# A change to a kernel

A Trainium2 kernel in raw Bass. Each change is traced through the code before it is run; then its result is given, and at the end why.

## The inputs

From the reference program:

~~~python
D_MODEL = 1024
BATCH = 1
SEQ = 512
DEPTH = 2
GRID_W = 64
CTX_LEN = 256
CONV_W = 512
CONV_K = 31
CONV_GROUPS = 8
RWKV_W = D_MODEL - CONV_W
HEAD = 64
N_HEADS = RWKV_W // HEAD
DECAY_RANK = 64
ICLR_RANK = 64
GATE_RANK = 160
SHIFT_K = 3
CONV_IN = 2 * CONV_W
RWKV_IN = 3 * RWKV_W + DECAY_RANK + ICLR_RANK + GATE_RANK
IN_COLS = CONV_IN + RWKV_IN
D_FF = -(-8 * D_MODEL // (3 * 256)) * 256
RMS_EPS = 1e-6
LN_EPS = 1e-5
GN_EPS = 64e-5
DECAY_SCALE = 0.606531
DEPTH_2 = 1
HEAD_DIM = 64
GQA_HEADS = 8
GQA_KV_HEADS = 2
GQA_GROUP = GQA_HEADS // GQA_KV_HEADS
DIFF_HEADS = 4
DIFF_V_DIM = 2 * HEAD_DIM
MIX_WIDTH = GQA_HEADS * HEAD_DIM + DIFF_HEADS * DIFF_V_DIM
A_Q_COLS = GQA_HEADS * HEAD_DIM
A_KV_COLS = GQA_KV_HEADS * HEAD_DIM
B_QK_COLS = DIFF_HEADS * 2 * HEAD_DIM
B_V_COLS = DIFF_HEADS * DIFF_V_DIM
QKV_COLS = A_Q_COLS + 2 * A_KV_COLS + 2 * B_QK_COLS + B_V_COLS
Q_BLOCK = 128
ROPE_THETA = 10000.0
N_EXPERTS = 32
TOP_K = 4
D_FF_2 = D_MODEL
SWIGLU_LIMIT = 7.0
def setup_inputs(seed=0):
    out = dict(first_inputs(seed))
    for name, value in second_inputs(seed + 1).items():
        if name != "x":
            out[name + "_2"] = value
    return out
def setup_inputs(seed=0):
    import zlib
    import numpy as np
    out = dict(_drawn_inputs(seed))
    spreads = {}
    factors = {'norm1_g': 3.325,
     'norm2_g': 4.054,
     'conv_b': 4.714,
     'cnorm_g': 6.199,
     'cnorm_b': 6.209,
     'decay_up': 3.767,
     'gn_g': 7.01,
     'gn_b': 6.611,
     'g_attn_2': 4.298,
     'gqa_q_norm_2': 8.0,
     'gqa_k_norm_2': 8.0,
     'diff_lambda_2': 2.799,
     'diff_subln_2': 3.944,
     'b_router_2': 17.981,
     'b_in_2': 8.0,
     'b_out_2': 25.687,
     'g_ffn_2': 2.785}
    for name, (base, spread) in spreads.items():
        noise = np.random.default_rng([zlib.crc32(name.encode()), seed]).standard_normal(out[name].shape)
        drawn = base * np.exp(spread * noise) if base else spread * noise
        out[name] = __import__('jax').numpy.asarray(drawn.astype(out[name].dtype))
    for name, factor in factors.items():
        out[name] = (out[name] * factor).astype(out[name].dtype)
    return out
~~~

## The kernel

This version passes the check below. Parts that the changes do not touch are left out, as marked.

~~~python
import numpy as np
from contextlib import ExitStack, contextmanager
import concourse.bass as bass
from concourse import mybir
F32 = mybir.dt.float32
U32, I32, F32R = mybir.dt.uint32, mybir.dt.int32, mybir.dt.float32r
ALU = mybir.AluOpType
ACT = mybir.ActivationFunctionType
AX_X = mybir.AxisListType.X
P = 128
DM = 1024
KT = DM // P
SEQ, CTX = 512, 256
# ... lines 14 to 16 left out
W = XO + SEQ
TAPS = 31
PADW = GAP + W + GAP
FT = 22
RING = 4
SLOT = 2048
# ... lines 23 to 25 left out
LEVELS = (2, 4, 8, 16, 32)
KEYS = CTX + SEQ
TK, TQ = KEYS // P, SEQ // P
# ... lines 29 to 34 stand in the diff
EPS, LN_EPS, GN_EPS = 1e-6, 1e-5, 64e-5
LAMBDA_INIT = 0.8 - 0.6 * float(np.exp(0.0))
LAYER_VECS = [("ada_b", 48), ("norm1", 8), ("norm2", 8), ("k_k", 4), ("k_a", 4), ("r_k", 4), ("gn_g", 4),
              ("gn_b", 4), ("conv_b", 4), ("cn_g", 4), ("cn_b", 4), ("conv_w", 4 * TAPS), ("shift_w", 48)]
VECS = [(f"{n}{l}", c) for l in range(2) for n, c in LAYER_VECS] + [
    ("final1", 8), ("ada_b2", 48), ("norm12", 8), ("norm22", 8), ("q_norm", 1), ("k_norm", 1), ("subln", 1),
    ("final2", 8), ("cond0", 16), ("cond1", 16)]
# ... lines 42 to 49 stand in the diff
NC2 = sum(c for _, c in CON2)
NV = sum(c for _, c in VECS)
CONSTS = [("ident", 128), ("mean_dm", 128), ("head_mean", 128), ("head_sum", 128), ("scan", 512),
          ("tri", 4 * C), ("level", 2 * len(LEVELS) * C), ("level1", 2 * C), ("id64", C), ("quarters", 2)]
COFF = {}
for _n, _c in CONSTS:
    COFF[_n] = (sum(c for _, c in COFF.values()), _c)
NC = sum(c for _, c in CONSTS)
# ... lines 58 to 64 left out
def input_steps(layer):
    n, turn = 0, None
    for slot in range(12):
# ... lines 68 to 70 left out
        if turn:
            yield "turn", turn, None
            turn = None
        for i in range(2 * slot, 2 * slot + 2):
            yield "mod", mod_groups(layer)[i // 4], i % 4
        if i % 4 == 3:
            turn = mod_groups(layer)[i // 4]
    yield "turn", turn, None
EARLY_TAPS = 20
CONV_ORDER = conv_order()
class Counts:
    def __init__(self):
        self.seen, self.turn, self.per = {}, None, {}
    def value(self, sem, n):
        return n if self.turn is None else self.turn * self.per[sem] + n
    def next(self, sem, more=1):
        self.seen[sem] = self.seen.get(sem, 0) + more
        return self.value(sem, self.seen[sem])
    def skip(self, sem, more=1):
        self.seen[sem] = self.seen.get(sem, 0) + more
    @contextmanager
    def loop(self, eng, loops, per):
        start = dict(self.seen)
        self.per = per
        if len(loops) == 1:
            with eng.Fori(0, loops[0]) as e:
                self.turn = e
                yield e, e
                self.turn = None
        else:
            with eng.Fori(0, loops[0]) as r:
                with eng.Fori(0, loops[1]) as e:
                    self.turn = r * loops[1] + e
                    yield self.turn, e
                    self.turn = None
        turns = int(np.prod(loops))
        for sem in set(self.seen) | set(per):
            n = self.seen.get(sem, 0) - start.get(sem, 0)
            assert n == per.get(sem, 0), (sem, n, per.get(sem, 0))
            self.seen[sem] = start.get(sem, 0) + n * turns
# ... lines 111 to 113 left out
        self.tile, self.last = 0, {}
# ... lines 115 to 121 left out
        self.last[j] = (owner, self.n[owner])
# ... lines 123 to 142 left out
class Chunk:
# ... lines 144 to 153 left out
    def count(self, name, g):
        _, o, n = self.plan[name, g]
# ... lines 156 to 158 left out
    for turns, first, last in ((CS, (0, CTX - C), (XO, XO + SEQ - C)), (XS, (XO, XO + SEQ - C), None)):
# ... lines 160 to 169 left out
def build(nc, ins, out):
    ctx = ExitStack()
    with ctx:
# ... lines 173 to 178 left out
        def sem(name):
            return ctx.enter_context(nc.semaphore(name))
        xt = sb("xt", KT * W).rearrange("p (k w) -> p k w", k=KT)
        ht, ht_low = (t.rearrange("p (k w) -> p k w", k=KT) for t in sb_split("ht", KT * W))
        ring, ring_low = (t.rearrange("p (s c) -> p s c", s=RING) for t in sb_split("ring", RING * SLOT))
# ... lines 184 to 189 left out
        ahead, ahead_parts = sb_split("ahead", 4 * 512)
        work, work_parts = sb_split("work", 12 * W + 4 * W + 4 * W + 4 * PADW + 4 * W + 4450)
# ... lines 192 to 208 left out
        at = [0]
        def carve(n):
            at[0] += n
            assert at[0] <= work.shape[1], at[0]
            return work[:, at[0] - n:at[0]]
        con2 = carve(NC2)
# ... lines 215 to 217 left out
        pt_buf = carve(2 * TK * SEQ).rearrange("p (b t q) -> p b t q", b=2, t=TK)
        sq_buf = work[:, at[0] - 2 * TK * SEQ:at[0] - 2 * TK * SEQ + 6 * KEYS].rearrange("p (k c) -> p k c", k=6)
        prob = carve(6 * KEYS).rearrange("p (b c) -> p b c", b=6)
        neg_max, row_sum, row_inv = carve(64), carve(64), carve(64)
        lam = sb("lam", 8)
        rope_tmp = carve(SEQ)
        row_2, cond_wide_2 = prob.rearrange("p b c -> p (b c)")[:, 0:2048].rearrange("p (b c) -> p b c", b=2), prob.rearrange(
            "p b c -> p (b c)")[:, 2048:2048 + KT * 32].rearrange("p (b k c) -> p b k c", b=1, k=KT)
# ... lines 226 to 238 stand in the diff
        idxf = carve(TQ * 8).rearrange("p (t c) -> p t c", t=TQ)
        expv, rank_j, place = (carve(TQ * TOPK).rearrange("p (t j) -> p t j", t=TQ) for _ in range(3))
        entry = carve(TQ * TOPK * 2).rearrange("p (t j c) -> p t j c", t=TQ, j=TOPK)
        esum, einv = carve(TQ), carve(TQ)
        table = carve(ROUNDS * NE * 2).rearrange("p (r e c) -> p r e c", r=ROUNDS, e=NE)
        flag = carve(4)
        out_buf = y_tok = htok
        htok_rows = nc.dram_tensor("htok_rows", (SEQ + P, DM), F32, kind="Internal").ap()
        sum_rows = nc.dram_tensor("sum_rows", (SEQ + P, DM), F32, kind="Internal").ap()
        places = nc.dram_tensor("places", (SEQ * NE, 2), F32, kind="Internal").ap()
        psum = ctx.enter_context(nc.psum_tensor("psum", [P, 8 * 512], F32))[:, :].rearrange("p (b c) -> p b c", b=8)
# ... lines 250 to 255 left out
        def C2(name):
            o, c = C2OFF[name]
            return con2[:, o:o + c]
        ident = Cn("ident")
# ... lines 260 to 263 left out
        slot_loaded = [sem(f"slot_loaded{i}") for i in range(RING)]
        slot_used = sem("slot_used")
        ready = {o: sem(f"product_ready_{o}") for o in ("dve", "act")}
        freed = {o: sem(f"product_read_{o}") for o in ("dve", "act")}
        dve_chain = sem("dve_chain")
# ... lines 269 to 313 left out
        htok_ready = sem("htok_ready")
        htok_out = sem("htok_out")
        bias_ready = sem("bias_ready")
        bias_out = sem("bias_out")
        places_ready = sem("places_ready")
        places_out = sem("places_out")
# ... lines 320 to 326 stand in the diff
        out_done = sem("out_done")
        y_ready = sem("y_ready")
        scattered = sem("scattered")
        sums_in = sem("sums_in")
        fin_sum = sem("fin_sum")
        glu_ready = sem("glu_ready")
        sig_ready = sem("sig_ready")
        act_ready = sem("act_ready")
# ... lines 335 to 342 left out
        fin_x = sem("fin_x")
        fin_tok = sem("fin_tok")
# ... lines 345 to 350 stand in the diff
            return t[..., 0:CTX]
        def parts(with_ctx):
# ... lines 353 to 400 left out
        def _(sp):
            sp.dma_start(vec, ins["vecs"]).then_inc(consts_in, 16)
            sp.dma_start(con, ins["consts"]).then_inc(consts_in, 16)
            stream = ins["stream"]
            n_slots = stream.shape[0]
            for s in range(RING):
                sp.dma_start(ring[:, s, :], stream[s]).then_inc(slot_loaded[s], 16)
                if s == 0:
                    for k in range(KT):
                        sp.dma_start(xs(xt[:, k, :]), ins["x_cm"][:, k, :]).then_inc(x_in, 16)
                        sp.dma_start(cs(xt[:, k, :]), ins["ctx_cm"][:, k, :]).then_inc(x_in, 16)
            with sp.Fori(1, n_slots // RING) as turn:
                for s in range(RING):
# ... lines 414 to 439 stand in the diff
            sp.reg_load(over, flag[0:1, 0:1].bitcast(mybir.dt.int32))
            with sp.If_eq(over, 1):
                for r in range(1, ROUNDS):
                    experts(r)
            for t in range(TQ):
                sp.wait_ge(fin_row, t + 1)
                sp.dma_start(out[0, P * t:P * t + P, :], out_buf[:, t, :]).then_inc(stored, 16)
            sp.wait_ge(stored, 16 * TQ)
        @block.gpsimd
        def _(pool):
            pool.dma_start(places, ins["no_places"]).then_inc(blank_in, 16)
            for rows in (htok_rows, sum_rows):
                pool.dma_start(rows[SEQ:SEQ + P, :], ins["blank"]).then_inc(blank_in, 16)
            pool.wait_ge(attention_free, 1)
# ... lines 454 to 459 stand in the diff
            pool.wait_ge(places_ready, 1)
            for t in range(TQ):
                for j in range(TOPK):
                    pool.indirect_dma_start(places, bass.IndirectOffsetOnAxis(ap=place[:, t, j:j + 1].bitcast(U32), axis=0),
                                            entry[:, t, j, :], None).then_inc(places_out, 16)
            pool.wait_ge(places_out, 16 * TQ * TOPK)
            pool.dma_start(table.rearrange("p r e c -> p r (e c)"), places.rearrange("(r p e) c -> p r (e c)", r=ROUNDS, p=P)
                           ).then_inc(table_in, 16)
            for t in range(TQ):
                pool.wait_ge(bias_ready, t + 1)
                pool.dma_start(sum_rows[P * t:P * t + P, :], y_bias[:, t, :]).then_inc(bias_out, 16)
# ... lines 471 to 474 left out
            def gather(n):
                if n:
                    pool.wait_ge(turned, n)
                pool.indirect_dma_start(x_tok, None, htok_rows, tokens_of(n)).then_inc(gathered, 16)
            def scatter(n):
                pool.wait_ge(y_ready, n + 1)
                if n:
                    pool.wait_ge(scattered, 16 * n)
                else:
                    pool.wait_ge(bias_out, 16 * TQ)
                pool.indirect_dma_start(sum_rows, tokens_of(n), y_sel, None, compute_op=ALU.add).then_inc(scattered, 16)
            def experts(r):
# ... lines 487 to 493 left out
                pool.wait_ge(scattered, 16 * (r + 1) * NE)
# ... lines 495 to 504 left out
        def _(pe):
            w = Counts()
            banks = Results()
            slot = [0]
            used_up = [0]
            row_filled = [0]
            def matmul(*args, **kwargs):
                mm = pe.matmul(*args, **kwargs)
                if used_up[0]:
                    mm.then_inc(slot_used, used_up[0])
                    used_up[0] = 0
                return mm
# ... lines 517 to 535 left out
            def mod_slot(wide):
                wt = take_slot().rearrange("p (k c) -> p k c", k=KT)
# ... lines 538 to 558 left out
            def input_projection(layer):
# ... lines 560 to 562 left out
                for step, n, h in input_steps(layer):
# ... lines 564 to 569 left out
                    if h == 0:
                        wt = take_slot().rearrange("p (k c) -> p k c", k=KT)
# ... lines 572 to 784 left out
            def qkv():
                pe.wait_ge(h_ready, w.next(h_ready, KT))
                pe.wait_ge(cond_spread, w.next(cond_spread))
                for n, cols in enumerate((256, 256, 128)):
                    wt = take_slot().rearrange("p (k c) -> p k c", k=KT)
# ... lines 790 to 799 left out
                for t in range(7):
                    wt = take_slot().rearrange("p (k c) -> p k c", k=KT)
# ... lines 802 to 814 left out
                for t in range(14):
# ... lines 816 to 820 left out
                    src = k_buf[:, t, CTX:KEYS] if t < 2 else q_buf[:, t - 2, :] if t < 10 else k_buf[:, t - 8, CTX:KEYS]
                    matmul(psum[:, 2 * j, :], C2("rot"), src, start=True, stop=True).then_inc(ready["dve"], 1)
            def attention():
                pe.wait_ge(roped, w.next(roped, 14))
                turned = {}
# ... lines 826 to 863 left out
            def routing():
# ... lines 865 to 904 left out
                    mm.then_inc(ready["act"], 1)
                used_up[0] += 1
# ... lines 907 to 975 stand in the diff
            output_projection_2()
# ... lines 977 to 983 stand in the diff
            pe.reg_load(over, flag[0:1, 0:1].bitcast(mybir.dt.int32))
            with pe.If_eq(over, 1):
# ... lines 986 to 988 left out
            for k in range(KT):
                for t in range(TQ):
                    mm = pe.transpose(psum[:, k, P * t:P * t + P], y_tok[:, t, P * k:P * k + P], ident)
# ... lines 992 to 1002 left out
        def _(dve):
            w = Counts()
            banks = Results()
            tt, ts, stt = dve.tensor_tensor, dve.tensor_scalar, dve.scalar_tensor_tensor
            def modulation(layer, q0, q1):
# ... lines 1008 to 1016 left out
                stt(g[:, h], m[:, 3 * h + 1], 1.0, norm_g, ALU.add, ALU.mult).then_inc(modulated, 1)
# ... lines 1018 to 1055 left out
            def conv_taps(layer, first, last):
                for i in range(first, last):
                    k, c, before = CONV_ORDER[i]
                    a = 0 if layer == 0 else XO
                    src, acc, wt = zp[:, c, k + a:k + W], scr[:, c, a:W], V(f"conv_w{layer}", c * TAPS + k)
# ... lines 1061 to 1067 left out
            def token_shift(layer, n):
# ... lines 1069 to 1071 left out
                dst = (rkv[:, n, :] if n < 12 else lo[:, n - 12, :])[0:rows]
                src = tmp[0:rows, n % 2, :]
# ... lines 1074 to 1132 left out
            def recurrence(layer):
# ... lines 1134 to 1139 left out
                low = Cn("level").bitcast(U32).rearrange("p (m h o c) -> p m h o c", m=len(LEVELS), h=2, o=1)
# ... lines 1141 to 1355 left out
            def norm_and_rope():
# ... lines 1357 to 1360 left out
                for t in range(6):
                    dve.wait_ge(gstd, w.next(gstd))
                    dst, a = (k_buf[:, t, :], 0) if t < 2 else (q_buf[:, t - 2, :], CTX)
                    stt(dst, dst, V("k_norm" if t < 2 else "q_norm"), sq_buf[:, t, a:KEYS], ALU.mult, ALU.mult).then_inc(qk_normed, 1)
                dve.wait_ge(qk_normed, w.next(qk_normed, 6))
                for t in range(14):
                    j = banks.pair("dve")
                    dve.wait_ge(ready["dve"], banks.n["dve"])
                    dst = k_buf[:, t, CTX:KEYS] if t < 2 else q_buf[:, t - 2, :] if t < 10 else k_buf[:, t - 8, CTX:KEYS]
# ... lines 1370 to 1422 left out
            def routing():
# ... lines 1424 to 1430 left out
                iota = C2("iota")
# ... lines 1432 to 1442 left out
                picks = idxf[:, :, 0:TOPK]
# ... lines 1444 to 1447 left out
                dve.tensor_reduce(picked, hot.rearrange("p t j e -> p t e j"), AX_X, ALU.add).then_inc(gates_ready, 1)
                dve.wait_ge(gates_ready, w.next(gates_ready))
                dve.wait_ge(top_exp, w.next(top_exp))
                dve.tensor_reduce(esum, expv, AX_X, ALU.add).then_inc(dve_chain, 1)
# ... lines 1452 to 1454 left out
                tt(expv, expv, einv.rearrange("p (t o) -> p t o", o=1).to_broadcast([P, TQ, TOPK]), ALU.mult).then_inc(dve_chain, 1)
# ... lines 1456 to 1459 left out
                dve.tensor_copy(entry[:, :, :, 0].bitcast(U32), C2("ids").rearrange("p (t o) -> p t o", o=1).to_broadcast([P, TQ, TOPK]))
                dve.tensor_copy(entry[:, :, :, 1], expv)
                dve.wait_ge(dve_chain, w.next(dve_chain, TQ))
                dve.tensor_reduce(gates, hot_gate.rearrange("p t j e -> p t e j"), AX_X, ALU.add).then_inc(gates_ready, 1)
# ... lines 1464 to 1470 left out
                dve.tensor_reduce(rank_j, hot_rank, AX_X, ALU.add).then_inc(dve_chain, 1)
                dve.wait_ge(dve_chain, w.next(dve_chain))
                stt(place.bitcast(U32), rank_j, float(NE), picks, ALU.mult, ALU.add).then_inc(places_ready, 1)
                dve.wait_ge(places_ready, w.next(places_ready))
# ... lines 1475 to 1478 left out
                ts(flag[:, 0:1].bitcast(mybir.dt.int32), esum[:, 0:1], float(CAP), None, ALU.is_gt).then_inc(rank_ready, 1)
                dve.wait_ge(rank_ready, w.next(rank_ready))
                j = banks.pair("dve")
                dve.wait_ge(ready["dve"], banks.n["dve"])
# ... lines 1483 to 1523 stand in the diff
            dve.wait_ge(ctx2_in, 16)
            updated()
# ... lines 1526 to 1547 left out
            tt(xs(ht), xs(xt), xs(xt), ALU.mult).then_inc(fin_sq, 1)
            dve.wait_ge(fin_std, 1)
            for k in range(KT):
                stt(xs(xt[:, k, :]), xs(xt[:, k, :]), V("final2", k), xs(rs), ALU.mult, ALU.mult).then_inc(fin_x, 1)
# ... lines 1552 to 1555 left out
        def _(act):
# ... lines 1557 to 1592 left out
            def raw_column(layer, n):
# ... lines 1594 to 1599 left out
                dst = tmp[0:rows, n % 2, 1:1 + W]
# ... lines 1601 to 1758 left out
            def projections():
# ... lines 1760 to 1766 left out
                for t in range(14):
# ... lines 1768 to 1771 left out
                    dst = k_buf[:, t if t < 2 else t - 8, CTX:KEYS] if keys else q_buf[:, t - 2, :]
# ... lines 1773 to 1800 left out
            def attention():
                n_map = [0]
                for step, n in attention_steps():
                    head, qt, maps = GROUPS[n]
                    if step == "scores":
                        for _ in maps:
# ... lines 1807 to 1811 left out
                            src = psum[:, 2 * j:2 * j + 2, :].rearrange("p b c -> p (b c)")[:, 0:KEYS]
                            fn(prob[:, m % 6, :], src, ACT.Exp, bias=neg_max[:, m:m + 1], scale=0.125, accum_out=row_sum[:, m:m + 1]
                               ).then_inc(freed["act"], 1)
                    elif step == "turn_over":
                        j = banks.pair("act")
                        act.wait_ge(ready["act"], banks.n["act"])
                        src = psum[:, 2 * j:2 * j + 2, :].rearrange("p b c -> p (b c)")[:, 0:KEYS].rearrange("p (t q) -> p t q", q=P)
                        fn(pt_buf[:, head % 2, :, P * qt:P * qt + P], src, ACT.Copy).then_inc(freed["act"], 1)
                    else:
                        j = banks.pair("act")
                        act.wait_ge(ready["act"], banks.n["act"])
                        if head < 8:
                            r = slice(64 * (head % 2), 64 * (head % 2) + 64)
                            fn(xs(ht[r, head // 2, :]), psum[r, 2 * j, :], ACT.Copy).then_inc(freed["act"], 1)
                        else:
# ... lines 1827 to 1829 left out
                            fn(junk, junk, ACT.Copy).then_inc(freed["act"], 1)
                for t in range(4):
                    j = banks.pair("act")
                    act.wait_ge(ready["act"], banks.n["act"])
                    fn(q_buf[:, t, :], psum[:, 2 * j, :], ACT.Ln, bias=EPS, scale=float(DM // P)).then_inc(freed["act"], 1)
# ... lines 1835 to 1837 left out
            def routing():
                for t in range(TQ):
                    banks.pair("dve")
                for t in range(TQ):
                    j = banks.pair("act")
                    act.wait_ge(ready["act"], banks.n["act"])
                    fn(htok[:, t, :], psum[:, 2 * j:2 * j + 2, :].rearrange("p b c -> p (b c)"), ACT.Copy).then_inc(freed["act"], 1)
                    act.wait_ge(freed["act"], banks.n["act"])
                    fn(junk, junk, ACT.Copy).then_inc(htok_ready, 1)
                act.wait_ge(top_ready, w.next(top_ready))
                fn(expv, expv, ACT.Exp).then_inc(top_exp, 1)
                for _ in range(TQ + 2):
                    banks.pair("dve")
                for t in range(TQ):
                    j = banks.pair("act")
                    act.wait_ge(ready["act"], banks.n["act"])
# ... lines 1854 to 1862 stand in the diff
            def gated_rows(first=False):
                act.wait_ge(gate_copied, w.next(gate_copied))
                act.wait_ge(out_done, w.next(out_done))
                if not first:
# ... lines 1867 to 1884 stand in the diff
            fn(lam[:, 2:4], lam[:, 0:2], ACT.Exp).then_inc(lam_exp, 1)
            act.wait_ge(modulated, w.next(modulated, 2))
# ... lines 1887 to 1889 left out
            for _ in range(8):
# ... lines 1891 to 1902 left out
            fn(xs(rs), psum[:, 0, :], ACT.Ln, bias=EPS).then_inc(fin_log, 1)
            act.wait_ge(fin_log, 1)
            fn(xs(rs), xs(rs), ACT.Exp, scale=-0.5).then_inc(fin_std, 1)
def constants():
    c = np.zeros((P, NC), np.float32)
    def put(name, a):
        o, n = COFF[name]
        c[:, o:o + n] = a
# ... lines 1911 to 1921 left out
    lows = []
# ... lines 1923 to 1930 left out
def lay_out(inp):
# ... lines 1932 to 1934 left out
    def put(name, a):
        o, n = VOFF[name]
        vecs[:, o:o + n] = a
# ... lines 1938 to 1941 left out
        for n, src in (("k_k", "k_k"), ("k_a", "k_a"), ("r_k", "r_k"), ("gn_g", "gn_g"), ("gn_b", "gn_b"),
                       ("conv_b", "conv_b"), ("cn_g", "cnorm_g"), ("cn_b", "cnorm_b")):
# ... lines 1944 to 1956 left out
    put("q_norm", np.tile(np.asarray(inp["gqa_q_norm_2"][0]), 2)[:, None])
    put("k_norm", np.tile(np.asarray(inp["gqa_k_norm_2"][0]), 2)[:, None])
# ... lines 1959 to 2007 left out
    while len(stream) < MIX_SLOTS:
        stream.append(np.zeros_like(s))
    return vecs, stream
def second_constants(inp):
    c = np.zeros((P, NC2), np.float32)
    def put(name, a):
        o, n = C2OFF[name]
# ... lines 2015 to 2021 stand in the diff
    rot[i[first] + 16, i[first]] = -1.0
    rot[i[~first] - 16, i[~first]] = 1.0
    put("rot", rot)
    t = np.arange(SEQ)
    freq = 10000.0 ** (-np.arange(16) / 16.0)
    pos = np.where(((i % 64) < 32)[:, None], (t // GRID_W)[None, :], (t % GRID_W)[None, :])
    ang = pos * freq[i % 16][:, None]
    put("cos", np.cos(ang))
# ... lines 2030 to 2035 stand in the diff
def no_places():
    t = np.zeros((SEQ * NE, 2), np.uint32)
    t[:, 0] = SEQ + (np.arange(SEQ * NE) // NE) % P
    return t.view(np.float32)
def columns(x):
    x = np.asarray(x)
    return np.ascontiguousarray(x.T.reshape(KT, P, -1).transpose(1, 0, 2))
def kernel(**inputs):
    from concourse import bacc
    from concourse.bass_utils import run_bass_kernel_spmd
# ... lines 2046 to 2052 stand in the diff
    out = nc.dram_tensor("out_0_dram", (1, SEQ, DM), F32, kind="ExternalOutput").ap()
    build(nc, ins, out)
    r = run_bass_kernel_spmd(nc, [arrays], core_ids=[0])
    return r.results[0]["out_0_dram"]
~~~

## The check

Each version is built for the chip and then run in the instruction-level simulator with its race detector on. The run must end, and the outputs must be finite and agree with the reference within bounds. A version can fail by a data race, a semaphore race, a deadlock, NaN or inf, wrong values, a read of memory that it has not written, or a refusal by the build. The simulator fills memory that was never written with NaN and refuses most reads of bytes that still belong to an earlier tile. The race detector takes semaphore waits and drains, with what follows from them, as order. Queue order serves between TensorE's matmuls and transposes, except in the row-tile case below; on another engine it does not order a compute instruction's write after an earlier compute instruction's read, whatever the distance. It also counts as data races, when nothing orders them, two engines on one PSUM bank and 32-partition quadrant, reads included; two matmuls from different row tiles of one tiling mode into one bank and quadrant; and two Pool instructions in which different Q7 cores both read or both write the same 16 partitions, the cores being counted from each operand's start partition. A wait on an engine's compute instruction covers its earlier compute instructions. Most reads of SBUF or PSUM bytes last written under another tensor's name are refused, padding included.

## Change 1, to the kernel above

~~~diff
--- before.py
+++ after.py
@@ -29,6 +29,8 @@
 NE, TOPK, CAP = 32, 4, P
 ROUNDS = SEQ // CAP
 EXPERT_SLOTS = 12
+EXPERT_RING, HIGHS = 6, 4
+SPLIT_SLOTS = KT
 FF_SLOT = (50, 126)
 MIX_SLOTS = 192
 ALPHA, LIMIT = 1.702, 7.0
@@ -42,8 +44,8 @@
 VOFF = {}
 for _n, _c in VECS:
     VOFF[_n] = (sum(c for _, c in VOFF.values()), _c)
-CON2 = [("lam", 256), ("b_router", 32), ("b_in", 512), ("rot", 128), ("cos", 512), ("sin", 512), ("before", 128),
-        ("ones", 128), ("iota", 32), ("ids", TQ)]
+CON2 = [("lam", 256), ("b_router", 32), ("rot", 128), ("cos", 512), ("sin", 512), ("before", 128),
+        ("ones", 128), ("iota", 32), ("ids", TQ), ("pick", NE)]
 C2OFF = {}
 for _n, _c in CON2:
     C2OFF[_n] = (sum(c for _, c in C2OFF.values()), _c)
@@ -226,13 +228,25 @@
         at[0] = NC2
         htok = carve(TQ * DM).rearrange("p (t c) -> p t c", t=TQ)
         y_bias = carve(TQ * DM).rearrange("p (t c) -> p t c", t=TQ)
-        x_sel = carve(DM).rearrange("p (k c) -> p k c", k=KT)
+        y_bias_parts = work_parts[:, at[0] - TQ * DM:at[0]]
         glu, lin, sig, act = carve(DM), carve(DM), carve(DM), carve(DM)
+        b_raw = work[0:2 * NE, at[0] - 4 * DM:at[0] - 2 * DM]
+        def carve_parts(n):
+            return carve(n), work_parts[:, at[0] - n:at[0]]
+        x_high, x_low = (carve_parts(DM)[1].rearrange("p (k c) -> p k c", k=KT) for _ in range(2))
+        (act_high, act_high_r), act_low = carve_parts(DM), carve_parts(DM)[1]
+        b_parts = carve_parts(2 * DM)[1][0:2 * NE, :]
+        one_hot = carve_parts(P)[1][0:2 * NE, :]
+        highs = [ahead_parts, None, ht_low.rearrange("p k w -> p (k w)")[:, 2 * SLOT:3 * SLOT], y_bias_parts[:, 0:SLOT]]
+        slots_ht = [[t.rearrange("p k w -> p (k w)")[:, SLOT * i:SLOT * i + SLOT] for i in range(2)] for t in (ht, ht_low)]
+        raw_slots = [ring[:, i, :] for i in range(RING)] + slots_ht[0]
+        low_slots = [ring_low[:, i, :] for i in range(RING)] + slots_ht[1]
         x_tok, y_sel = carve(DM), carve(DM)
         place_gate = carve(2)
         gate_t = carve(SEQ)
-        picks = lambda: carve(TQ * TOPK * NE).rearrange("p (t j e) -> p t j e", t=TQ, j=TOPK)
-        hot, hot_gate, hot_rank = picks(), picks(), picks()
+        temp = carve(SLOT)
+        highs[1] = work_parts[:, at[0] - SLOT:at[0]]
+        hot, hot_gate, hot_rank = (temp[:, 512 * i:512 * i + 512].rearrange("p (t j e) -> p t j e", t=TQ, j=TOPK) for i in range(3))
         rank, gates, picked, logit = (carve(TQ * NE).rearrange("p (t c) -> p t c", t=TQ) for _ in range(4))
         top8 = carve(TQ * 8).rearrange("p (t c) -> p t c", t=TQ)
         idx8 = carve(TQ * 8).rearrange("p (t c) -> p t c", t=TQ)
@@ -320,7 +334,18 @@
         table_in = sem("table_in")
         gathered = sem("gathered")
         turned = sem("turned")
-        x_copied = sem("x_copied")
+        eslot_loaded = [sem(f"eslot_loaded{i}") for i in range(EXPERT_RING)]
+        eslot_used = sem("eslot_used")
+        high_ready = sem("high_ready")
+        low_ready = sem("low_ready")
+        b_raw_in = sem("b_raw_in")
+        bias_split = sem("bias_split")
+        x_high_ready = sem("x_high_ready")
+        x_low_ready = sem("x_low_ready")
+        act_turned = sem("act_turned")
+        act_high_ready = sem("act_high_ready")
+        act_low_ready = sem("act_low_ready")
+        one_hot_ready = sem("one_hot_ready")
         hidden_done = sem("hidden_done")
         hidden_read = sem("hidden_read")
         gate_copied = sem("gate_copied")
@@ -345,6 +370,23 @@
         fin_row = sem("fin_row")
         passed_pe = sem("passed_pe")
         passed_dve = sem("passed_dve")
+        def eslot(r, e, j):
+            return r * NE * EXPERT_SLOTS + (j if type(e) is int and e == 0 else KT - EXPERT_SLOTS + j), e
+        def eslot_count(r, e, j, less=0):
+            n, e = eslot(r, e, j)
+            return e * EXPERT_SLOTS + (n + 1 - less)
+        def eslot_landed(r, e, j):
+            n, e = eslot(r, e, j)
+            return eslot_loaded[n % EXPERT_RING], e * (16 * EXPERT_SLOTS // EXPERT_RING) + 16 * (n // EXPERT_RING + 1)
+        def split_count(r, e, j, less=0):
+            n = r * NE * SPLIT_SLOTS + (j if type(e) is int and e == 0 else KT - SPLIT_SLOTS + j)
+            return e * SPLIT_SLOTS + (n + 1 - less)
+        def expert_turns(r, turn, loop):
+            turn(r, 0)
+            turn(r, 1)
+            with loop(NE - 3) as (i, _):
+                turn(r, i + 2)
+            turn(r, NE - 1, last=True)
         def xs(t):
             return t[..., XO:XO + SEQ]
         def cs(t):
@@ -414,26 +456,38 @@
                     sp.wait_ge(slot_used, turn * RING + (s + 1 - RING))
                     sp.dma_start(ring[:, s, :], stream[bass.ds(turn * RING + s, 1)].rearrange("o p c -> (o p) c")
                                  ).then_inc(slot_loaded[s], 16)
-            def expert_weights(e, j, wait):
-                if wait is not None:
-                    sp.wait_ge(slot_used, wait)
+            def expert_weights(e, j, n):
                 if j < KT:
                     src = ins["w_in"][bass.ds(e, 1), P * j:P * j + P, :].rearrange("o p c -> (o p) c")
-                    dst = ring[:, j % RING, :]
+                    dst = raw_slots[n % EXPERT_RING]
                 else:
                     f = 2 * P * (j - KT)
                     src = ins["w_out"][bass.ds(e, 1), f:f + 2 * P, :].rearrange("o (f p) c -> (o p) f c", p=P)
-                    dst = ring[:, j % RING, :].rearrange("p (f c) -> p f c", f=2)
-                sp.dma_start(dst, src).then_inc(slot_loaded[j % RING], 16)
+                    dst = raw_slots[n % EXPERT_RING].rearrange("p (f c) -> p f c", f=2)
+                sp.dma_start(dst, src).then_inc(eslot_loaded[n % EXPERT_RING], 16)
             def experts(r):
-                first = MIX_SLOTS + r * NE * EXPERT_SLOTS
+                first = r * NE * EXPERT_SLOTS
                 for j in range(KT):
-                    expert_weights(0, j, first + j + 1 - RING)
+                    if r or j >= EXPERT_RING:
+                        sp.wait_ge(eslot_used, first + j + 1 - EXPERT_RING)
+                    elif j == 0:
+                        sp.wait_ge(slot_used, MIX_SLOTS - 3)
+                    elif j == 1:
+                        sp.wait_ge(slot_used, MIX_SLOTS - 2)
+                    elif j == 2:
+                        sp.wait_ge(bias_ready, TQ)
+                    elif j == 3:
+                        sp.wait_ge(slot_loaded[RING - 1], 16 * MIX_SLOTS // RING)
+                    else:
+                        sp.wait_ge(htok_ready, TQ)
+                    expert_weights(0, j, first + j)
                 with sp.Fori(1, NE) as e:
                     for j in range(EXPERT_SLOTS):
-                        expert_weights(e - 1 if j >= KT else e, j, e * EXPERT_SLOTS + (first + KT - EXPERT_SLOTS + j + 1 - RING))
-                for j in range(KT, EXPERT_SLOTS):
-                    expert_weights(NE - 1, j, first + (NE - 1) * EXPERT_SLOTS + j + 1 - RING)
+                        sp.wait_ge(eslot_used, eslot_count(r, e, j, EXPERT_RING))
+                        expert_weights(e - 1 if j >= KT else e, j, eslot(r, e, j)[0])
+                for j in range(EXPERT_SLOTS - KT):
+                    sp.wait_ge(eslot_used, eslot_count(r, NE, j, EXPERT_RING))
+                    expert_weights(NE - 1, KT + j, eslot(r, NE, j)[0])
             experts(0)
             sp.wait_ge(rank_ready, 1)
             over = sp.alloc_register("over_sp")
@@ -454,6 +508,8 @@
             pool.dma_start(con2, ins["con2"]).then_inc(con2_in, 16)
             pool.dma_start(cs(xt), ins["ctx2_cm"]).then_inc(ctx2_in, 16)
             pool.wait_ge(blank_in, 16 * 3)
+            pool.wait_ge(htok_ready, 1)
+            pool.dma_start(b_raw, ins["b_in"]).then_inc(b_raw_in, 16)
             for t in range(TQ):
                 pool.wait_ge(htok_ready, t + 1)
                 pool.dma_start(htok_rows[P * t:P * t + P, :], htok[:, t, :]).then_inc(htok_out, 16)
@@ -907,69 +963,76 @@
                 for o in ("dve", "act"):
                     pe.wait_ge(freed[o], banks.n[o])
                 banks.last = {}
+            pending = [0]
+            def flush(mm):
+                if pending[0]:
+                    mm.then_inc(eslot_used, pending[0])
+                    pending[0] = 0
+                return mm
             def turn_tokens():
                 pe.wait_ge(gathered, w.next(gathered, 16))
                 for k in range(KT):
-                    mm = pe.transpose(psum[:, 4 + k // 4, P * (k % 4):P * (k % 4) + P], x_tok[:, P * k:P * k + P], ident)
+                    mm = flush(pe.transpose(psum[:, 4 + k // 4, P * (k % 4):P * (k % 4) + P], x_tok[:, P * k:P * k + P], ident))
                 mm.then_inc(turned, 1)
-            def expert_in(slot):
-                pe.wait_ge(x_copied, w.next(x_copied))
+            def turn_act(tokens):
+                if tokens:
+                    pe.wait_ge(x_high_ready, w.next(x_high_ready))
+                    pe.wait_ge(x_low_ready, w.next(x_low_ready))
+                pe.wait_ge(act_ready, w.next(act_ready))
                 for k in range(KT):
-                    wt = slot(k)
-                    for f in range(16):
-                        mm = matmul(psum[:, f // 4, P * (f % 4):P * (f % 4) + P], wt[:, P * f:P * f + P], x_sel[:, k, :],
-                                    start=(k == 0 and f % 4 == 0), stop=(k == KT - 1), skip_group_check=True)
-                    used_up[0] += 1
+                    mm = flush(pe.transpose(psum[:, 4 + k // 4, P * (k % 4):P * (k % 4) + P], act[:, P * k:P * k + P], ident))
+                mm.then_inc(act_turned, 1)
+            def expert_in(r, e):
+                pe.wait_ge(one_hot_ready, w.next(one_hot_ready))
+                if r or type(e) is not int or e:
+                    pe.wait_ge(hidden_read, w.next(hidden_read))
+                for b in range(4):
+                    flush(pe.matmul(psum[:, b, :], one_hot, b_parts[:, 512 * b:512 * b + 512], start=True, stop=False))
+                for k in range(KT):
+                    n = eslot(r, e, k)[0]
+                    high, low = highs[k % HIGHS], low_slots[n % EXPERT_RING]
+                    pe.wait_ge(low_ready, split_count(r, e, k))
+                    for x, wt in ((x_high, high), (x_high, low), (x_low, high)):
+                        for b in range(4):
+                            mm = flush(pe.matmul(psum[:, b, :], x[:, k, :], wt[:, 512 * b:512 * b + 512], start=False,
+                                                 stop=(k == KT - 1 and x is x_low)))
+                    pending[0] += 1
                 mm.then_inc(hidden_done, 1)
-            def expert_out(slot, first=False):
-                pe.wait_ge(act_ready, w.next(act_ready))
+            def expert_out(r, e, j0, first=False):
                 if not first:
                     pe.wait_ge(y_ready, w.next(y_ready))
                 for h in range(4):
-                    wt = slot(KT + h).rearrange("p (f c) -> p f c", f=2)
+                    n = eslot(r, e, j0 + h)[0]
+                    wt = raw_slots[n % EXPERT_RING].rearrange("p (f c) -> p f c", f=2)
+                    pe.wait_ge(*eslot_landed(r, e, j0 + h))
                     for f in range(2):
                         for c in range(2):
-                            mm = matmul(psum[:, 6 + c, :], act[:, P * (2 * h + f):P * (2 * h + f) + P], wt[:, f, 512 * c:512 * c + 512],
-                                        start=(h == 0 and f == 0), stop=(h == 3 and f == 1))
-                    used_up[0] += 1
+                            mm = flush(pe.matmul(psum[:, 6 + c, :], act_high[:, P * (2 * h + f):P * (2 * h + f) + P], wt[:, f, 512 * c:512 * c + 512],
+                                                 start=(h == 0 and f == 0), stop=(h == 3 and f == 1)))
+                    pending[0] += 1
                 mm.then_inc(out_done, 1)
+            def act_split():
+                pe.wait_ge(act_high_ready, w.next(act_high_ready))
             def experts(r):
-                first = MIX_SLOTS + r * NE * EXPERT_SLOTS
-                def slot_of_turn(e):
-                    def slot(j):
-                        n = first - (EXPERT_SLOTS - KT) + j
-                        whole = (n // RING + 1) * 16
-                        pe.wait_ge(slot_loaded[j % RING], e * (16 * EXPERT_SLOTS // RING) + whole)
-                        return ring[:, j % RING, :]
-                    return slot
-                def slot_of_last(j):
-                    pe.wait_ge(slot_loaded[j % RING], 16 * ((first + (NE - 1) * EXPERT_SLOTS + j) // RING + 1))
-                    return ring[:, j % RING, :]
-                def slot_of_first(j):
-                    pe.wait_ge(slot_loaded[j % RING], 16 * ((first + j) // RING + 1))
-                    return ring[:, j % RING, :]
-                if r:
-                    pe.wait_ge(y_ready, w.next(y_ready))
+                def turn(r, e, last=False):
+                    start = type(e) is int and e == 0
+                    expert_in(r, e)
+                    if not start:
+                        act_split()
+                    if not last:
+                        turn_tokens()
+                    if not start:
+                        expert_out(r, e, KT, r == 0 and type(e) is int and e == 1)
+                    turn_act(not last)
                 turn_tokens()
-                expert_in(slot_of_first)
-                turn_tokens()
-                pe.wait_ge(hidden_read, w.next(hidden_read))
-                expert_in_out = {x_copied: 1, gathered: 16, hidden_read: 1, act_ready: 1}
-                expert_in(slot_of_turn(1))
-                turn_tokens()
-                expert_out(slot_of_turn(1), True)
-                with w.loop(pe, [NE - 3], {**expert_in_out, y_ready: 1}) as (i, _):
-                    assert used_up[0] == 1
-                    pe.wait_ge(hidden_read, w.next(hidden_read))
-                    expert_in(slot_of_turn(i + 2))
-                    turn_tokens()
-                    expert_out(slot_of_turn(i + 2))
-                    assert used_up[0] == 1
-                pe.wait_ge(hidden_read, w.next(hidden_read))
-                expert_in(slot_of_turn(NE - 1))
-                expert_out(slot_of_turn(NE - 1))
-                expert_out(slot_of_last)
-                pe.wait_ge(hidden_read, w.next(hidden_read))
+                pe.wait_ge(x_high_ready, w.next(x_high_ready))
+                pe.wait_ge(x_low_ready, w.next(x_low_ready))
+                per = {one_hot_ready: 1, hidden_read: 1, act_high_ready: 1, gathered: 16, y_ready: 1, x_high_ready: 1, x_low_ready: 1,
+                       act_ready: 1}
+                expert_turns(r, turn, lambda n: w.loop(pe, [n], per))
+                act_split()
+                expert_out(r, NE, 0)
+                flush(pe.transpose(psum[:, 0, 0:P], ident, ident))
             mean_square(True)
             qkv()
             attention()
@@ -977,7 +1040,7 @@
             mean_square(False)
             routing()
             assert slot[0] == MIX_SLOTS - 1
-            used_up[0] += 1
+            pe.wait_ge(bias_split, 1)
             experts(0)
             pe.wait_ge(rank_ready, 1)
             over = pe.alloc_register("over_pe")
@@ -1483,41 +1546,60 @@
                 dve.tensor_copy(gate_t[0:NE, :], psum[0:NE, 2 * j, :]).then_inc(freed["dve"], 1)
                 for t in range(TQ):
                     banks.pair("act")
-            def expert_hidden(e):
-                dve.wait_ge(hidden_done, w.next(hidden_done))
-                bias = C2("b_in")
-                for dst, b, c in ((glu, 0, 0), (lin, 2, KT)):
-                    bc = bias[:, bass.ds(e * 16 + c, KT)].rearrange("p (k c) -> p k c", c=1).to_broadcast([P, KT, P])
-                    ins = tt(dst.rearrange("p (k c) -> p k c", k=KT), psum[:, b:b + 2, :].rearrange("p b (k c) -> p (b k) c", c=P), bc, ALU.add)
-                ins.then_inc(hidden_read, 1)
-                dve.wait_ge(hidden_read, w.next(hidden_read))
-                ts(glu, glu, LIMIT, None, ALU.min).then_inc(glu_ready, 1)
-                dve.wait_ge(glu_ready, w.next(glu_ready))
-                ts(lin, lin, LIMIT, -LIMIT, ALU.min, ALU.max).then_inc(dve_chain, 1)
+                split_bias()
+            def split_bias():
+                dve.wait_ge(b_raw_in, 16)
+                dve.tensor_copy(b_parts, b_raw).then_inc(dve_chain, 1)
                 dve.wait_ge(dve_chain, w.next(dve_chain))
-                stt(lin, lin, 1.0, glu, ALU.add, ALU.mult).then_inc(dve_chain, 1)
-                dve.wait_ge(dve_chain, w.next(dve_chain))
-            def expert_act(first=False):
-                if not first:
-                    dve.wait_ge(out_done, w.next(out_done))
-                dve.wait_ge(sig_ready, w.next(sig_ready))
-                tt(act, sig, lin, ALU.mult).then_inc(act_ready, 1)
-                dve.wait_ge(act_ready, w.next(act_ready))
+                lows = slice(NE, 2 * NE)
+                tt(b_parts[lows], b_raw[lows], b_parts[lows].bitcast(F32), ALU.subtract).then_inc(bias_split, 1)
+                dve.wait_ge(bias_split, w.next(bias_split))
+            def split_low(r, e, j):
+                n = eslot(r, e, j)[0]
+                dve.wait_ge(high_ready, split_count(r, e, j))
+                k = n % EXPERT_RING
+                tt(low_slots[k], raw_slots[k], highs[j % HIGHS].bitcast(F32), ALU.subtract).then_inc(low_ready, 1)
+            def pick_expert(e):
+                dve.tensor_copy(one_hot, C2("pick")[0:2 * NE, bass.ds(e, 1) if type(e) is not int else slice(e, e + 1)].to_broadcast([2 * NE, P])
+                                ).then_inc(one_hot_ready, 1)
+            def tokens_low():
+                dve.wait_ge(x_high_ready, w.next(x_high_ready))
+                tt(x_low, psum[:, 4:6, :].rearrange("p b (k c) -> p (b k) c", c=P), x_high.bitcast(F32), ALU.subtract).then_inc(x_low_ready, 1)
             def expert_gate(r, e, first=False):
                 if not first:
                     dve.wait_ge(y_ready, w.next(y_ready))
                 dve.tensor_copy(place_gate[:, 0:1], table[:, r].rearrange("p e c -> p (e c)")[:, bass.ds(2 * e + 1, 1)]).then_inc(gate_copied, 1)
                 dve.wait_ge(gate_copied, w.next(gate_copied))
             def experts(r):
-                def turn(e, first=False):
-                    expert_hidden(e)
-                    expert_act(first and r == 0)
-                    expert_gate(r, e, first and r == 0)
+                def turn(r, e, last=False):
+                    start = type(e) is int and e == 0
+                    split_low(r, e, 0)
+                    split_low(r, e, 1)
+                    for j in range(2, KT):
+                        split_low(r, e, j)
+                    dve.wait_ge(hidden_done, w.next(hidden_done))
+                    ts(glu, psum[:, 0:2, :].rearrange("p b c -> p (b c)"), LIMIT, None, ALU.min).then_inc(glu_ready, 1)
+                    dve.wait_ge(glu_ready, w.next(glu_ready))
+                    ts(lin, psum[:, 2:4, :].rearrange("p b c -> p (b c)"), LIMIT, -LIMIT, ALU.min, ALU.max).then_inc(hidden_read, 1)
+                    dve.wait_ge(hidden_read, w.next(hidden_read))
+                    if not last:
+                        pick_expert(e + 1)
+                    stt(lin, lin, 1.0, glu, ALU.add, ALU.mult).then_inc(dve_chain, 1)
+                    dve.wait_ge(dve_chain, w.next(dve_chain))
+                    dve.wait_ge(sig_ready, w.next(sig_ready))
+                    tt(act, sig, lin, ALU.mult).then_inc(act_ready, 1)
+                    dve.wait_ge(act_ready, w.next(act_ready))
+                    if not last:
+                        tokens_low()
+                    if not start:
+                        expert_gate(r, e - 1, r == 0 and type(e) is int and e == 1)
                 dve.wait_ge(table_in, 16)
-                turn(0, True)
-                per = {out_done: 1, y_ready: 1, gate_copied: 1, hidden_done: 1, hidden_read: 1, glu_ready: 1, sig_ready: 1, act_ready: 1, dve_chain: 2}
-                with w.loop(dve, [NE - 1], per) as (i, _):
-                    turn(i + 1)
+                pick_expert(0)
+                tokens_low()
+                per = {y_ready: 1, gate_copied: 1, hidden_done: 1, hidden_read: 1, glu_ready: 1, sig_ready: 1, act_ready: 1, dve_chain: 1,
+                       x_high_ready: 1}
+                expert_turns(r, turn, lambda n: w.loop(dve, [n], per))
+                expert_gate(r, NE - 1)
             dve.memset(mark, 0.0).then_inc(attention_free, 1)
             dve.wait_ge(attention_free, w.next(attention_free))
             dve.wait_ge(con2_in, 16)
@@ -1854,9 +1936,18 @@
                     fn(y_bias[:, t, :], psum[:, 2 * j:2 * j + 2, :].rearrange("p b c -> p (b c)"), ACT.Copy).then_inc(freed["act"], 1)
                     act.wait_ge(freed["act"], banks.n["act"])
                     fn(junk, junk, ACT.Copy).then_inc(bias_ready, 1)
-            def copy_tokens():
+            def split_high(r, e, j):
+                n = eslot(r, e, j)[0]
+                act.wait_ge(*eslot_landed(r, e, j))
+                if r or type(e) is not int or e or j >= HIGHS:
+                    act.wait_ge(eslot_used, eslot_count(r, e, j, HIGHS if j >= HIGHS else EXPERT_SLOTS - KT + HIGHS if type(e) is not int or e > 1 else HIGHS))
+                fn(highs[j % HIGHS], raw_slots[n % EXPERT_RING], ACT.Copy).then_inc(high_ready, 1)
+            def tokens_high():
                 act.wait_ge(turned, w.next(turned))
-                fn(x_sel, psum[:, 4:6, :].rearrange("p b (k c) -> p (b k) c", c=P), ACT.Copy).then_inc(x_copied, 1)
+                fn(x_high, psum[:, 4:6, :].rearrange("p b (k c) -> p (b k) c", c=P), ACT.Copy).then_inc(x_high_ready, 1)
+            def act_high_part():
+                act.wait_ge(act_turned, w.next(act_turned))
+                fn(act_high, psum[:, 4:6, :].rearrange("p b c -> p (b c)"), ACT.Copy).then_inc(act_high_ready, 1)
             def sigmoid():
                 act.wait_ge(glu_ready, w.next(glu_ready))
                 fn(sig, glu, ACT.Sigmoid, scale=ALPHA).then_inc(sig_ready, 1)
@@ -1867,18 +1958,26 @@
                     act.wait_ge(scattered, w.next(scattered, 16))
                 fn(y_sel, psum[:, 6:8, :].rearrange("p b c -> p (b c)"), ACT.Identity, scale=place_gate[:, 0:1]).then_inc(y_ready, 1)
             def experts(r):
-                copy_tokens()
-                copy_tokens()
-                sigmoid()
-                copy_tokens()
-                sigmoid()
-                gated_rows(r == 0)
-                with w.loop(act, [NE - 3], {turned: 1, glu_ready: 1, gate_copied: 1, out_done: 1, scattered: 16}) as (i, _):
-                    copy_tokens()
+                def turn(r, e, last=False):
+                    n = e if type(e) is int else 2
+                    split_high(r, e, 0)
+                    split_high(r, e, 1)
+                    if n >= 2:
+                        gated_rows(r == 0 and type(e) is int and e == 2)
+                    if n >= 1:
+                        act_high_part()
+                    for j in range(2, KT):
+                        split_high(r, e, j)
                     sigmoid()
-                    gated_rows()
-                sigmoid()
+                    if not last:
+                        tokens_high()
+                act.wait_ge(bias_out, 16 * TQ)
+                act.wait_ge(places_ready, 1)
+                tokens_high()
+                per = {turned: 1, glu_ready: 1, gate_copied: 1, out_done: 1, scattered: 16, act_turned: 1}
+                expert_turns(r, turn, lambda n: w.loop(act, [n], per))
                 gated_rows()
+                act_high_part()
                 gated_rows()
             act.wait_ge(x_updated, w.next(x_updated))
             act.wait_ge(lam_ready, w.next(lam_ready))
@@ -2015,7 +2114,6 @@
         c[:, o:o + n] = a
     put("lam", np.asarray(inp["diff_lambda_2"][0]).reshape(1, -1))
     put("b_router", np.asarray(inp["b_router_2"][0])[None, :])
-    put("b_in", np.asarray(inp["b_in_2"][0]).reshape(NE, 16, P).transpose(2, 0, 1).reshape(P, -1))
     i = np.arange(P)
     first = (i % 32) < 16
     rot = np.zeros((P, P), np.float32)
@@ -2030,6 +2128,7 @@
     put("sin", np.sin(ang))
     put("before", i[:, None] < i[None, :])
     put("ones", 1.0)
+    put("pick", i[:, None] % NE == np.arange(NE)[None, :])
     put("iota", np.arange(NE)[None, :])
     put("ids", i[:, None] + P * np.arange(TQ)[None, :])
     return c
@@ -2046,7 +2145,7 @@
     inp = {k: np.asarray(v) for k, v in inputs.items()}
     vecs, stream = lay_out(inp)
     arrays = dict(vecs=vecs, consts=constants(), stream=np.stack(stream), x_cm=columns(inp["x"][0]), ctx_cm=columns(inp["ctx"][0]),
-                  blank=np.zeros((P, DM), np.float32), no_places=no_places(), con2=second_constants(inp), ctx2_cm=columns(inp["ctx_2"][0]),
+                  blank=np.zeros((P, DM), np.float32), b_in=np.concatenate([np.asarray(inp["b_in_2"][0])] * 2), no_places=no_places(), con2=second_constants(inp), ctx2_cm=columns(inp["ctx_2"][0]),
                   w_in=np.ascontiguousarray(inp["w_in_2"][0]), w_out=np.ascontiguousarray(inp["w_out_2"][0]))
     nc = bacc.Bacc("TRN2", target_bir_lowering=False, num_devices=1)
     ins = {n: nc.dram_tensor(n, a.shape, F32, kind="ExternalInput").ap() for n, a in arrays.items()}
~~~

### Trace

**1. Hunks in order.**
- Constants: `EXPERT_RING, HIGHS = 6, 4`, `SPLIT_SLOTS = KT`. `con2` loses `b_in` and gains `pick`.
- Carving: `x_sel` goes. `x_high`, `x_low`, `act_high`, `b_parts`, `one_hot`, `temp`, four `highs`, six `raw_slots`/`low_slots` (ring plus two pieces of `ht`) arrive.
- Semaphores: `x_copied` goes; `eslot_loaded`, `eslot_used`, `high_ready`, `low_ready` and others arrive.
- Helpers: `eslot`, `eslot_count`, `eslot_landed`, `split_count`, `expert_turns`.
- SP: expert weights load through a six-slot ring.
- Pool: loads `b_raw`.
- PE: banks 0-3 hold tokens by hidden, three split products each; banks 4-5 take token and act transposes; banks 6-7 take the output.
- DVE: low parts, one-hot pick, clamps, `act`, gate.
- ACT: high parts, `act_high`, sigmoid, gated rows, in `expert_turns` order.
- Host: `pick` and a doubled `b_in`.

**2. Slot numbers.** `eslot(0,0,j)` gives 0..7. `eslot(0,1,0)` gives n = -4, e = 1, which is slot 8; n % 6 = 2 and 8 % 6 = 2 agree. `eslot_landed` gives 32·1 + 16·(-1+1) = 32, the second load of ring slot 2. The tail `eslot(r, NE, 0)` is 384 - 4 = 380, the last four. SP loads w_in of e, then w_out of e-1; PE consumes `expert_in(r, e)` and then `expert_out(r, e, KT, …)`, the same order. The numbering agrees.

**3. Release of slots.** `pending[0] += 1` follows each slot's last matmul and the next PE instruction carries the increment. Every turn ends in `turn_act`, whose first transpose flushes, so `pending` is 0 at both ends of the loop body. The Trainium skill's TensorE page says matmuls complete in program order, so the increment covers the slot's readers.

**4. Can ACT overwrite a high buffer in use?** For e=1, j=0, `less` = 4 gives 12 - 4 + 1 - 4 = 5; the last user was e=0, j=4, count 5. For e=2, `less` = 4+4 = 8 gives 24 - 4 + 1 - 8 = 13; the last user was e=1, j=4, which is slot 12, count 13. For j ≥ 4, `less` = 4 names the slot four earlier in the same expert. DVE's read of the high precedes `low_ready`, on which PE waits before releasing. Nothing is overtaken.

**5. In-place low part.** `tt(low_slots[k], raw_slots[k], highs[...].bitcast(F32), ALU.subtract)` follows `high_ready`, so ACT has read the raw bytes. PE waits on `low_ready`. w_out slots are never split, and PE reads them raw after `eslot_landed`. How `sb_split` names its views lies in left-out lines.

**6. Banks 4-5.** `turn_tokens` writes them; ACT `tokens_high` reads after `turned`; DVE `tokens_low` reads after `x_high_ready`; `turn_act(True)` waits for both `x_high_ready` and `x_low_ready`. ACT's `act_high_part` reads next, and PE's `act_split()` waits on `act_high_ready` before the following `turn_tokens`. The two readers and the writer are chained.

**7. Banks 0-3 and the bias.** PE waits on `hidden_read`, carried by the `lin` clamp, before which DVE has waited for the `glu` clamp too. `one_hot` [64,128] against `b_parts` [64,512] with `pick` = i % 32 sums the high row and the low row. `b_parts[lows]` and `b_raw[lows]` both start at partition 32, one quadrant. The rewrite of `one_hot` follows `hidden_done`. The arithmetic holds.

**8. What does ACT's first `gated_rows` wait for?** `expert_turns` runs `turn(r, 0)`, `turn(r, 1)`, then `with loop(NE - 3) as (i, _): turn(r, i + 2)`, then `turn(r, NE - 1, last=True)`. In ACT's `turn`, `n = e if type(e) is int else 2`.
- e=0: n=0, no `gated_rows`.
- e=1: n=1, only `act_high_part`.
- Loop trip 0: e = i + 2 is a loop expression, so n=2 and the call is `gated_rows(r == 0 and type(e) is int and e == 2)`. `type(e) is int` is false, so `first` is False, though this is the very first gated row.

With `first` False, ACT executes `act.wait_ge(scattered, w.next(scattered, 16))`. Nothing in ACT's experts code counted `scattered` before, so inside the loop the value is turn·16 + 16, and on trip 0 it is 16. The `per` entry `scattered: 16` matches one such wait per trip, so the builder's assertion passes.

**9. Who raises `scattered` to 16?** The printed increment is Pool's `indirect_dma_start(sum_rows, …).then_inc(scattered, 16)` in `scatter(n)`, which starts with `pool.wait_ge(y_ready, n + 1)`. For n=0 it needs `y_ready` ≥ 1. The only increment of `y_ready` is the `fn(y_sel, …).then_inc(y_ready, 1)` that follows ACT's blocked wait. ACT waits for scatter 0; scatter 0 waits for ACT.

**10. Could another increment break the cycle?** Pool's end condition, `pool.wait_ge(scattered, 16 * (r + 1) * NE)`, allows 16 per expert, exactly the NE scatters. Blank rows count on `blank_in` and bias rows on `bias_out`. A total agrees: ACT makes 29 waits in the loop, one at e=31 and two in the tail, 32 in all, so the last asks for 512 before producing the 32nd row, while 31 scatters give 496. The removed code called `gated_rows(r == 0)` outside the loop with a true `first`, which skipped this wait; now no call has `first` True.

**11. What stops with it?** ACT hangs after `split_high` 0 and 1 of expert 2. DVE's `split_low` j=2 waits on `high_ready`, PE waits on `low_ready` for k=2, SP on `eslot_used`, and Pool on `y_ready`. DVE's own first test, `type(e) is int and e == 1`, and PE's are made at the unrolled turn 1 and do hold.

**12. Faults met earlier?** Expert-0 writes are guarded: `highs[3]` in `y_bias` by `bias_out`, `temp` by `places_ready`, the `ht` slots by `htok_ready`, `b_raw` by `htok_ready` ≥ 1. Left-out lines hide some readers, but no printed line shows an unordered pair before expert 2.

**13. Weighing.** The cycle in steps 8-10 occurs on every schedule and for any inputs. No data race or build refusal appears in the printed lines ahead of it. The forecast is a hang at ACT's wait on `scattered` in the first trip of its expert loop.

Verdict before the run: it deadlocks (chance of passing: 3 in 100).

### Result

The version deadlocked.

~~~text
DeadlockException: Deadlock detected!
simulate(): machine quiescent with 32 timeline(s) still parked — deadlock:
  core 0 I-15138: parked on SemWait { wait: SyncWait { sync_type: semaphore, id: 175, ant_name: Some("low_ready"), wait_mode: sem_ge_reg, wait_value: None, wait_reg: Some("PE_tmp_15135") }, receive_overhead_ns: 29 }
  core 0 I-22060: parked on SemWait { wait: SyncWait { sync_type: semaphore, id: 174, ant_name: Some("high_ready"), wait_mode: sem_ge_reg, wait_value: None, wait_reg: Some("DVE_tmp_22057") }, receive_overhead_ns: 7 }
  core 0 I-24923: parked on SemWait { wait: SyncWait { sync_type: semaphore, id: 189, ant_name: Some("scattered"), wait_mode: sem_ge_reg, wait_value: None, wait_reg: Some("Activation_tmp_24920") }, receive_overhead_ns: 8 }
  core 0 I-24925: parked on Devi
~~~

## Trying a fix

Steps 8 to 10 found it: `Activation_tmp_24920` is ACT's wait on `scattered` in the first `gated_rows`, and `low_ready` and `high_ready` are the stalls of step 11. The message is cut at I-24925. A printed integer turn 2 must make `first` true.

~~~diff
--- before.py
+++ after.py
@@ -385,6 +385,7 @@
             turn(r, 0)
             turn(r, 1)
-            with loop(NE - 3) as (i, _):
-                turn(r, i + 2)
+            turn(r, 2)
+            with loop(NE - 4) as (i, _):
+                turn(r, i + 3)
             turn(r, NE - 1, last=True)
         def xs(t):
~~~

With e = 2 as an integer, ACT's first row skips `scattered`. The 28 loop trips, expert 31 and the tail then make 31 waits, ending at 496, which 31 scatters supply. PE, DVE and ACT share the helper, so their turns stay aligned, and `split_high` already tests e > 1. Each trip's counts are unchanged. The main risk is a race or a wrong value in later experts that the hang concealed. Chance of passing: 80 in 100.

The patched version passed the check.

The run confirms that the cycle on `scattered` is gone and that no hidden fault stops the check. It does not show whether the overflow rounds behind `If_eq(over, 1)` ran, and the patched version was not run on a chip. The patch cures the fault: the six-slot ring and the split products stay, at the price of one more unrolled turn. "must" is too strong: every wait of ACT on `scattered`, in the loop, at e=31 and in the tail, could also ask for 16 less.

## Why change 1 failed

The rule that decides the case comes from the code: two engines each wait for an increment that the other issues only after its own wait. The Trainium skill's page on debugging hangs lists an unsatisfiable set of semaphore waits as a cause of hangs, so a chip would hang too (not run). Before the change, the first row was a call outside the loop, where `r == 0` alone granted the exemption.

The trace in hindsight. The forecast was right. Step 8 decided it, by evaluating `type(e) is int` on the loop expression, and steps 9 and 10, which hold, closed the cycle. The message confirms step 11 for ACT, DVE and PE; its SP and Pool waits are not in the printed part. Steps 5 and 12 rested on left-out lines (`sb_split`, other readers of the reused buffers); the patched version keeps those lines and passes, which settles them for the simulator's check and for the branches that it ran.

To carry over. When a first-iteration exemption from a wait is tested on a Python integer index, as by `type(e) is int and e == 2`, check that this index is really unrolled as a Python integer. Inside the device loop here the test is silently false, and the first trip waits for an increment that only its own row can lead to.
